# A change to a kernel

A Trainium2 kernel in raw Bass. Each change is traced through the code before it is run; then its result is given, and at the end why.

## The inputs

From the reference program:

~~~python
D_MODEL = 1024
BATCH = 1
SEQ = 2048
DEPTH = 1
D_MIX = D_MODEL
D_RET = D_MIX // 2
D_POOL = D_MIX - D_RET
RET_HEADS = 8
RET_HEAD_DIM = D_RET // RET_HEADS
RET_CHUNK = 128
ROPE_BASE = 10000.0
POOL_WINDOWS = (2, 4, 8, 16)
POOL_GROUPS = len(POOL_WINDOWS)
POOL_GROUP_DIM = D_POOL // POOL_GROUPS
D_IN_PROJ = 4 * D_RET + D_POOL
N_EXPERTS = 32
TOP_K = 4
D_EXPERT = D_MODEL
SWIGLU_LIMIT = 7.0
SWIGLU_ALPHA = 1.702
PLE_DIM = 256
NORM_EPS = 1e-5
GN_EPS = 1e-5
D_MIX_2 = D_MODEL
ATTN_WIDTH = D_MIX_2 // 2
SSM_WIDTH = D_MIX_2 - ATTN_WIDTH
QK_NOPE_DIM = 128
QK_ROPE_DIM = 64
V_HEAD_DIM = 128
N_ATTN_HEADS = ATTN_WIDTH // V_HEAD_DIM
Q_RANK = D_MODEL // 4
KV_RANK = D_MODEL // 8
ROPE_THETA = 10000.0
Q_BLOCK = 128
SSM_GROUP_CH = 16
SSM_GROUPS = SSM_WIDTH // SSM_GROUP_CH
SSM_STATE = 64
DT_MIN = 1e-3
DT_MAX = 1e-1
EPS = 1e-6
SPLITS = (Q_RANK, KV_RANK, QK_ROPE_DIM, ATTN_WIDTH, SSM_WIDTH, SSM_WIDTH)
D_IN = sum(SPLITS)
_drawn_inputs = setup_inputs
def setup_inputs(seed=0):
    out = dict(first_inputs(seed))
    for name, value in second_inputs(seed + 1).items():
        if name != "x":
            out[name + "_2"] = value
    return out
def setup_inputs(seed=0):
    import zlib
    import numpy as np
    out = dict(_drawn_inputs(seed))
    spreads = {}
    factors = {'expert_b_gate_up': 4.244,
     'expert_b_down': 3.424,
     'norm_ple_w': 37.163,
     's5_lam_re_2': 200.0,
     'b_glu_2': 8.0,
     's5_lam_im_2': 30.176,
     's5_log_dt_2': 31.552,
     's5_b_re_2': 41.736,
     's5_b_im_2': 42.016,
     's5_c_re_2': 41.368,
     's5_c_im_2': 41.968}
    for name, (base, spread) in spreads.items():
        noise = np.random.default_rng([zlib.crc32(name.encode()), seed]).standard_normal(out[name].shape)
        drawn = base * np.exp(spread * noise) if base else spread * noise
        out[name] = __import__('jax').numpy.asarray(drawn.astype(out[name].dtype))
    for name, factor in factors.items():
        out[name] = (out[name] * factor).astype(out[name].dtype)
    return out
~~~

## The kernel

This version passes the check below. Parts that the changes do not touch are left out, as marked.

~~~python
from contextlib import ExitStack
import math
import numpy as np
import concourse.bass as bass
from concourse import mybir
F32 = mybir.dt.float32
I32 = mybir.dt.int32
U32 = mybir.dt.uint32
ALU = mybir.AluOpType
ACT = mybir.ActivationFunctionType
AX = mybir.AxisListType.X
P = 128
SEQ, D = 2048, 1024
TILES = SEQ // P
KD = D // P
BANK = 512
D_RET, HEADS, HD = 512, 8, 64
# ... lines 18 to 40 left out
    def link(self, ins):
        self.n += 1
        ins.then_inc(self.sem, 1)
        self.eng.wait_ge(self.sem, self.base + self.n)
# ... lines 45 to 67 left out
def rsqrt(dve, ch, y, x, t, done=None):
# ... lines 69 to 89 left out
OUT_FIRST, OUT_LAST = 8, 16
# ... lines 91 to 95 left out
def mixer_phase(nc, I, S):
    with ExitStack() as ctx:
        sb = lambda name, shape, dt=F32: ctx.enter_context(nc.sbuf_tensor(name, shape, dt))
        pb = lambda name, w: ctx.enter_context(nc.psum_tensor(name, [P, w], F32))
# ... lines 100 to 125 left out
        before = sb("before", [P, P])
# ... lines 127 to 189 left out
        SC = pb("SC", 2 * BANK)
        KV = pb("KV", BANK)
        Y = pb("Y", BANK)
        first_banks = [PJ[0], PJ[1], KV, Y, SC]
# ... lines 194 to 225 left out
        def _(sp):
            def load_x(t):
                sp.dma_start(x_sb[:, t % 3, :], x_t[t]).then_inc(s[f"x_in{t % 3}"], 16)
            def load_raw_in(h):
                if h > 3:
                    sp.wait_ge(s["lo_made"], h - 3)
                k, cols = h // 2, slice(h % 2 * HW, h % 2 * HW + HW)
# ... lines 233 to 273 left out
            def load_piece(t, j):
# ... lines 275 to 286 left out
                else:
                    m = j - OUT_FIRST
                    part, half, pair = m // 4, m % 4 // 2, m % 2
                    if part == 0:
                        sp.dma_start(slots[slot], S["w_out_rows"][2 * half + pair]).then_inc(arrived, 16)
                    else:
                        rows = I["w_out"][0, 2 * pair * P:(2 * pair + 2) * P, half * BANK:(half + 1) * BANK]
# ... lines 294 to 359 left out
        def _(pool):
# ... lines 361 to 372 left out
            for h in range(HEADS):
                half = slice(HD * (h % 2), HD * (h % 2) + HD)
                ch.link(pool.memset(chunk_decay[half, h // 2:h // 2 + 1], math.exp(P * LOG_GAMMA[h])))
# ... lines 376 to 382 left out
            def body(t):
                pool.wait_ge(s["pos_done"], t + 1)
                pool.sem_inc(s["slots_seen"], 1)
# ... lines 386 to 394 left out
            pool.sem_inc(s["lists_seen"], 1)
# ... lines 396 to 402 left out
        def _(act):
# ... lines 404 to 412 left out
            def copy_c(t, part):
                if part == 0:
                    act.wait_ge(s["pl_ps"], t + 1)
                    act.activation(catT[:, 4:8, :], SC[:, 0:BANK], ACT.Copy).then_inc(s["cat_ready"], 1)
                else:
                    act.wait_ge(s["ret_ps"], t + 1)
                    for k in range(4):
                        last = act.activation(catT[:, k, :], SC[:, BANK + k * P:BANK + (k + 1) * P], ACT.Copy, scale=gain_out[:, k:k + 1])
# ... lines 421 to 457 left out
            def body(t, par, has_prev, has_next):
# ... lines 459 to 466 left out
                act.activation(qT[:, :, :], SC[:, 0:BANK], ACT.Copy)
                act.activation(kT[:, :, :], SC[:, BANK:], ACT.Copy).then_inc(s["qkT_sb"], 1)
# ... lines 469 to 496 left out
                for n, done in enumerate(("h_half", "h_done")):
                    cols = slice(n * BANK, (n + 1) * BANK)
# ... lines 499 to 506 left out
                act.activation(hnT[:, 0:4, :], SC[:, 0:BANK], ACT.Copy).then_inc(s["hn_sb_done"], 1)
                act.activation(hnT[:, 4:8, :], SC[:, BANK:], ACT.Copy).then_inc(s["hn_sb_done"], 1)
            def high_in(h):
                k, cols = h // 2, slice(h % 2 * HW, h % 2 * HW + HW)
# ... lines 511 to 519 left out
            for h in range(HEADS):
                for n in range(2):
                    high_in(2 * h + n)
                half = slice(HD * (h % 2), HD * (h % 2) + HD)
                act.activation(decay[:, place_of(h), :], ahead[:, :], ACT.Exp, scale=LOG_GAMMA[h])
                act.activation(zeta[:, h:h + 1], back[:, :], ACT.Exp, scale=LOG_GAMMA[h])
                last = act.activation(xi[half, h // 2, :], step1[half, :], ACT.Exp, scale=LOG_GAMMA[h])
# ... lines 527 to 536 left out
        def _(dve):
# ... lines 538 to 553 left out
            def windows():
# ... lines 555 to 566 left out
                dve.sem_inc(s["dve_setup"], 1)
# ... lines 568 to 572 left out
            def low_in(h):
                k, cols = h // 2, slice(h % 2 * HW, h % 2 * HW + HW)
# ... lines 575 to 611 left out
            def body(t, par, has_prev, has_next):
# ... lines 613 to 676 left out
                for n, done in enumerate(("h_half", "h_done")):
                    cols = slice(n * BANK, (n + 1) * BANK)
# ... lines 679 to 760 left out
        def _(pe):
# ... lines 762 to 767 left out
            def arrived(half, c, j, skipped=0):
                n = c * PIECES + j - skipped
                pe.wait_ge(s[f"ring_in{n % SLOTS_IN}"], half * (16 * 2 * PIECES // SLOTS_IN) + 16 * (n // SLOTS_IN + 1))
                return n % SLOTS_IN
            def project(t, n, half, c):
# ... lines 773 to 776 left out
                out, cols = PJ[n % 2][:, :], slice(n * BANK, (n + 1) * BANK)
# ... lines 778 to 782 left out
                for two in range(2):
                    low = low_slot(arrived(half, c, (2 * n if n < 4 else OUT_LAST) + two))
# ... lines 785 to 794 left out
            def project_out(part, n, half, c, skipped):
                out, first, j = TR[:, n * BANK:(n + 1) * BANK], 4 * (1 - part), OUT_FIRST + 4 * part + 2 * n
                for pair in range(2):
                    rows = out_slot(arrived(half, c, j + pair, skipped))
# ... lines 799 to 834 left out
            def body(t, has_prev, has_next, has_two):
                par, half, c, skipped = t % 2, t // 2, t % 2, 0 if has_next else OUT_FIRST
                if has_next:
                    project(t + 1, 0, half, c)
# ... lines 839 to 849 left out
                for j in range(2 * PAIRS):
                    src = rot[:, 2 * j:2 * j + 2, :, :].rearrange("p h two f -> p h (two f)")
                    mm = pe.transpose(SC[:, j * P:(j + 1) * P], src, ident[:, :])
                mm.then_inc(s["qk_ps"], 1)
                if has_next:
                    project(t + 1, 1, half, c)
# ... lines 856 to 860 left out
                for h in range(HEADS):
                    rows = slice(HD * (h % 2), HD * (h % 2) + HD)
# ... lines 863 to 878 left out
                if has_next and has_prev:
                    project(t + 1, 2, half, c)
# ... lines 881 to 885 left out
                for g in range(GROUPS):
                    ug = slice(2 * BANK + g * P, 2 * BANK + (g + 1) * P)
                    pe.matmul(SC[:, g * P:(g + 1) * P], vgu[:, 1 - par, ug], band_prev[:, g, :],
                              start=True, stop=False)
                    mm = pe.matmul(SC[:, g * P:(g + 1) * P], vgu[:, par, ug],
# ... lines 891 to 904 left out
                if has_next:
                    project(t + 1, 3, half, c)
                pe.wait_ge(s["cat_ready"], t * 2 + 1)
                project_out(0, 0, half, c, skipped)
# ... lines 909 to 913 left out
                for a in range(PAIRS):
                    mm = pe.transpose(SC[:, BANK + a * P:BANK + (a + 1) * P], ret[:, 2 * a:2 * a + 2, :].rearrange("p h e -> p (h e)"), ident[:, :])
                mm.then_inc(s["ret_ps"], 1)
                project_out(0, 1, half, c, skipped)
# ... lines 918 to 921 left out
                project_out(1, 0, half, c, skipped)
                project_out(1, 1, half, c, skipped)
                if has_next:
                    project(t + 1, 4, half, c)
# ... lines 926 to 929 left out
                for k in range(KD):
                    mm = pe.transpose(SC[:, k * P:(k + 1) * P], hn_sb[:, k * P:(k + 1) * P], ident[:, :])
# ... lines 932 to 940 left out
            for k in range(KD):
# ... lines 942 to 944 left out
                for n, bank in enumerate(first_banks):
                    cols = slice(n * BANK, (n + 1) * BANK)
# ... lines 947 to 979 left out
A_PARTS = (slice(0, 4), slice(4, 6), slice(6, 8))
# ... lines 981 to 987 left out
        mm = pe.matmul(out, short(k), w_low(k), start=False, stop=(k == last))
# ... lines 989 to 991 left out
def expert_phase(nc, I, S):
    with ExitStack() as ctx:
        sb = lambda name, shape, dt=F32: ctx.enter_context(nc.sbuf_tensor(name, shape, dt))
        pb = lambda name, w: ctx.enter_context(nc.psum_tensor(name, [P, w], F32))
# ... lines 996 to 1018 left out
        names = """ident_ready rows_free ids_free ids_seen xT_ps x_hi_ready x_ready bg_in0 bg_in1 bg_in2
# ... lines 1020 to 1053 left out
        def place(m):
            c, k0, k1 = UNITS[m]
            return c, slice(k0, k1), stage[:, m % STAGES, 0:k1 - k0, :]
# ... lines 1057 to 1081 left out
        def _(pool):
            ch = Chain(pool, s["pool_chain"])
            make_identity(pool, ch, ident[:, :], s["ident_ready"])
            def gather(slot, g, n):
# ... lines 1086 to 1089 left out
                pool.sem_inc(s["rows_free"], 1)
                pool.wait_ge(s["ids_in"], g * 32 + 32)
                pool.sem_inc(s["ids_seen"], 1)
# ... lines 1093 to 1095 left out
                pool.sem_inc(s["ids_free"], 1)
# ... lines 1097 to 1109 left out
        def _(act):
            def bias(i, c):
                e = read(act, "order", i, E - 1)
                cols = slice(c * BANK, (c + 1) * BANK)
# ... lines 1114 to 1214 left out
            act.sem_inc(s["y_stored"], 16)
# ... lines 1216 to 1231 left out
            act.sem_inc(s["y_seen"], 1)
        @block.vector
        def _(dve):
            ch = Chain(dve, s["dve_chain"])
            dve.sem_inc(s["gu_taken"], 1)
            dve.sem_inc(s["y_taken"], 1)
# ... lines 1238 to 1250 left out
            def gates(e, g, c, n=P):
# ... lines 1252 to 1257 left out
                cols = slice(c * BANK, (c + 1) * BANK)
# ... lines 1259 to 1265 left out
                dve.sem_inc(s["gu_taken"], 1)
# ... lines 1267 to 1270 left out
            def take_y(e, g, n=P):
                assert ch.n == (3 * GU_CHUNKS if n == P else EXPERT_LINKS - 1), ch.n
                if n == P:
                    dve.sem_inc(s["dve_chain"], EXPERT_LINKS - ch.n)
# ... lines 1275 to 1352 left out
            def last(e, g, n):
                if n is None:
                    for c, work in enumerate((row_starts, experts_of_rows, rows_of_pairs)):
                        gates(e, g, c)
                        dve.sem_inc(s["low_free"], 1)
# ... lines 1358 to 1362 left out
                    dve.sem_inc(s["low_free"], 1)
# ... lines 1364 to 1403 left out
        def _(pe):
# ... lines 1405 to 1424 left out
            def short_of(out, bf, c, ks, n):
                for k in ks:
                    rows = slice(k % 2 * n, k % 2 * n + n)
# ... lines 1428 to 1483 left out
            pe.sem_inc(s["xT_ps"], 1)
            pe.wait_ge(s["ident_ready"], 1)
# ... lines 1486 to 1488 left out
Q_RANK, KV_RANK, ROPE_D, ATTN_W, SSM_W = 256, 128, 64, 512, 512
Z_COLS = Q_RANK + KV_RANK + ROPE_D + ATTN_W + 2 * SSM_W
Z_KV, Z_KR, Z_GA = Q_RANK, Q_RANK + KV_RANK, Q_RANK + KV_RANK + ROPE_D
# ... lines 1492 to 1508 left out
def inv_rms(dve, ch, y, total, t, count, eps, done=None):
# ... lines 1510 to 1512 left out
def combine_phase(nc, I, S):
    with ExitStack() as ctx:
        sb = lambda name, shape, dt=F32: ctx.enter_context(nc.sbuf_tensor(name, shape, dt))
        pb = lambda name, w: ctx.enter_context(nc.psum_tensor(name, [P, w], F32))
# ... lines 1517 to 1563 left out
        names = """gain_ple_in gain_pre_in gain_final_in ident_ready gate_scaled gate_hi gate_lo pp_loaded hT_hi_ready proj_hi proj_lo y_seen y_used h_loaded h2_done hT_ps hT_sb
# ... lines 1565 to 1634 left out
        def _(pool):
            ch = Chain(pool, s["pool_chain"])
            make_identity(pool, ch, ident[:, :], s["ident_ready"])
            def gather(t, par, has_prev):
                if has_prev:
                    pool.wait_ge(s["y_used"], t)
                    pool.sem_inc(s["y_seen"], 1)
                ch.link(pool.tensor_copy(slots[par][:, :], S["pos"][:, bass.ds(t * TOPK, TOPK)]))
                pool.sem_inc(s["y_seen"], 1)
# ... lines 1644 to 1647 left out
                pool.sem_inc(s["y_seen"], 1)
# ... lines 1649 to 1772 left out
        def _(dve):
# ... lines 1774 to 1786 left out
            def add_rows(t, par):
# ... lines 1788 to 1795 left out
                dve.sem_inc(s["y_used"], 1)
                dve.sem_inc(s["h2_done"], 1)
# ... lines 1798 to 1878 left out
            def steps():
# ... lines 1880 to 1887 left out
                dve.sem_inc(s["ang_ready"], 1)
# ... lines 1889 to 1930 left out
            def into_states(eighths):
                for n in eighths:
                    d, r = n // 4, n % 2
                    qs, shape = slice(n // 2 * EIGHT, (n // 2 + 1) * EIGHT), [P, EIGHT, T, GC]
# ... lines 1935 to 1960 left out
        def _(pe):
            pe.wait_ge(s["ident_ready"], 1)
# ... lines 1963 to 1972 left out
            def gate(t, halves=(0, 1)):
# ... lines 1974 to 1980 left out
                for n in halves:
                    out, cols = G[:, n * BANK:(n + 1) * BANK], slice(n * BANK, (n + 1) * BANK)
# ... lines 1983 to 2026 left out
A_HEADS, NOPE, VD = 4, 128, 128
QH = NOPE + ROPE_D
# ... lines 2029 to 2061 left out
FIRST_WORDS = 2 * A_HEADS * QH + A_HEADS * (NOPE + VD) + 3 + TILES * (RANK + ROPE_D)
# ... lines 2063 to 2072 left out
def first_of_attention(shared):
    at, views = 0, []
    for words in (2 * A_HEADS * QH, A_HEADS * (NOPE + VD), 2, 1, TILES * RANK, TILES * ROPE_D):
# ... lines 2076 to 2080 left out
def states_phase(nc, I, S):
    with ExitStack() as ctx:
# ... lines 2083 to 2114 left out
        names = """c_in u_in0 u_in1 skip_in ident_ready c_ps C_ready u_ps u_sb u_by_group0 u_by_group1 G_ready
# ... lines 2116 to 2128 left out
        def out_tables(dve, ch, d, part):
            qs = slice(d * QS + part * part_g, d * QS + (part + 1) * part_g)
            shape = [P, part_g, SLOTS, GC]
            order = slice(None, None, -1 if d else 1)
# ... lines 2133 to 2143 left out
        def _(sp):
# ... lines 2145 to 2164 left out
            for dst, cols in ((z_c, slice(Z_KV, Z_KR)), (z_kr, slice(Z_KR, Z_ATTN))):
# ... lines 2166 to 2171 left out
        def _(pool):
            ch = Chain(pool, s["pool_chain"])
            make_identity(pool, ch, ident[:, :], s["ident_ready"])
# ... lines 2175 to 2178 left out
        def _(act):
# ... lines 2180 to 2195 left out
            for n in range(4):
# ... lines 2197 to 2199 left out
                for g2 in range(2):
                    hp = slice(NS * g2, NS * g2 + NS)
# ... lines 2202 to 2210 left out
            for n in range(16):
                act.wait_ge(s["w_ps"], n + 1)
                d, first = n // 8, n % 8 // 2 * 8 + n % 2
                src, gs = PS[w_bank(n // 2, n % 2)][0:GC, :].rearrange("p (g m) -> p g m", g=4), slice(first, first + 7, 2)
# ... lines 2215 to 2220 left out
        def _(dve):
            ch = Chain(dve, s["dve_chain"])
            tt = lambda out, a, b, op: dve.tensor_tensor(out, a, b, op)
            for n in range(16):
                if n == 4:
# ... lines 2226 to 2232 left out
                    dve.sem_inc(s["angles_ready"], 1)
# ... lines 2234 to 2245 left out
            for d in range(2):
                for part in range(4):
                    out_tables(dve, ch, d, part)
                dve.sem_inc(s["G_ready"], 1)
# ... lines 2250 to 2264 left out
        def _(pe):
            pe.wait_ge(s["ident_ready"], 1)
# ... lines 2267 to 2285 left out
                    pe.wait_ge(s["C_ready"], 1)
                if b == 0:
                    pe.wait_ge(s[f"u_by_group{a}"], 1)
                for g in range(4):
                    src = u_perm[a][:, 4 * b + g, :, :].rearrange("p s h -> p (s h)")
                    mm = pe.transpose(PS[u_bank(n)][:, g * P:(g + 1) * P], src, ident[:, :])
                mm.then_inc(s["u_ps"], 1)
            pe.wait_ge(s["u_sb"], 16)
            for q in range(DQ):
                if q > 3:
                    pe.wait_ge(s["s_act"], q - 3)
                for g2 in range(2):
                    for r in range(2):
                        mm = pe.matmul(PS[q % 4][NS * g2:NS * g2 + NS, r * CHUNKS:(r + 1) * CHUNKS],
                                       A1[:, q, r, NS * g2:NS * g2 + NS], U[:, 2 * (q % QS) + g2, :], start=True, stop=True)
                mm.then_inc(s["s_ps"], 1)
            pe.wait_ge(s["s_act"], DQ)
            for n in range(0, 16, 2):
                d = n // 8
                pe.wait_ge(s["G_ready"], d + 1)
                if n > 3:
                    pe.wait_ge(s["w_sb"], n - 2)
                for g in range(4):
                    q = d * QS + n % 8 // 2 * 4 + g
                    for r in range(2):
                        for g2 in range(2):
                            hp = slice(NS * g2, NS * g2 + NS)
                            mm = pe.matmul(PS[w_bank(n // 2, g2)][0:GC, g * P:(g + 1) * P], b_bar[hp, r, q, :],
                                           G[hp, q, r, d * GC:(d + T) * GC], start=(r == 0), stop=(r == 1))
                mm.then_inc(s["w_ps"], 2)
def attention_phase(nc, I, S):
    with ExitStack() as ctx:
        sb = lambda name, shape, dt=F32: ctx.enter_context(nc.sbuf_tensor(name, shape, dt))
        pb = lambda name, w: ctx.enter_context(nc.psum_tensor(name, [P, w], F32))
        sem = lambda name: ctx.enter_context(nc.semaphore(name))
        w_uq, w_ukv, _, _, z_c, z_kr = first_of_attention(S["shared"])
        at = 4 * DQ
        def held(*shape):
            nonlocal at
            words = math.prod(shape)
            view = S["beside"][:, at:at + words]
            at += words
            if len(shape) == 1:
                return view
            names = "abc"[:len(shape)]
            return view.rearrange(f"p ({' '.join(names)}) -> p {' '.join(names)}", **dict(zip(names, shape)))
        w_uqT = held(2, A_HEADS, P)
        w_ukT = held(A_HEADS, P)
        c_hi = sb("ckv_hi", [P, SEQ], F32R)
        c_lo = sb("ckv_lo", [P, SEQ], BF16)
        kr_hi = sb("kr_hi", [P, SEQ], F32R)
        kr_lo = sb("kr_lo", [P, SEQ], BF16)
        qn_lo = sb("qn_lo", [P, 2, A_HEADS, P], F32R)
        qn_bf = sb("qn_bf", [P, 2, A_HEADS, P], BF16)
        w_abs = sb("w_abs", [P, 2, A_HEADS, RANK])
        ident = held(P)
        cos, sin = S["cos"], S["sin"]
        zqT = sb("zqT", [P, 2, SEQ])
        qn_hi = sb("qn_hi", [P, 2, A_HEADS, P], F32R)
        qr2 = sb("qr2", [P, A_HEADS, 2, ROPE_D])
        qr_hl = sb("qr_hl", [P, 2, A_HEADS, P], F32R)
        qr_bf = sb("qr_bf", [P, 2, A_HEADS, P], BF16)
        probs = S["probs"]
        z_q = probs[:, :, :].rearrange("p two (t d) -> p (two t) d", d=Q_RANK)
        probsT = S["shared"][:, FIRST_WORDS:FIRST_WORDS + 4 * BANK].rearrange("p (n c) -> p n c", n=4)
        kr2 = probsT[:, :, :].rearrange("p n (t two d) -> p (n t) two d", two=2, d=ROPE_D)
        outs = held(4, BANK)
        kr_t = [outs[:, n, :].rearrange("p (t f) -> p t f", f=ROPE_HALF) for n in range(4)]
        oT = outs[:, 0, :]
        o_sb = outs[:, 1:3, :]
        qr_t = [outs[:, 3, n * P:(n + 1) * P].rearrange("p (h f) -> p h f", f=ROPE_HALF) for n in range(4)]
        ntop = sb("ntop4", [P, 2])
        sums = sb("sums", [P, 2, A_HEADS])
        recip = sb("recip", [P, A_HEADS])
        X, lr2, li2 = S["X"], S["lr2"], S["li2"]
        scan = sb("scan", [P, 3, 2 * RUNS * DQ])
        kept, turned, carry = (scan[:, n, :].rearrange("p (d n r q) -> p d n r q", d=2, n=RUNS, r=2) for n in range(3))
        rest = S["shared"][:, FIRST_WORDS + 4 * BANK:FIRST_WORDS + 4 * BANK + 8 * DQ].rearrange("p (n r q) -> p n r q", n=4, r=2)
        st, run_lr, run_li = [rest[:, n] for n in range(2)], rest[:, 2], rest[:, 3]
        SC = pb("SC4", 4 * BANK)
# ... lines 2366 to 2372 stand in the diff
        ctx.enter_context(nc.allow_non_contiguous_dma(reason="gains, a word per partition"))
        ctx.callback(clear_semaphores, nc, s)
        block = ctx.enter_context(nc.Block())
        attn_t = S["attn"].rearrange("(t p) d -> t p d", p=P)
        c_rows = lambda kt: z_c[:, kt, :]
        @block.sync
        def _(sp):
            sp.wait_ge(S["lags_stored"], 16)
            for k in range(T):
                sp.dma_start(S["toep"][k * GC:(k + 1) * GC],
                             S["lags"][:, :, (T - 1 - k) * GC:(2 * T - 1 - k) * GC]).then_inc(s["toep_made"], 16)
            def store(t, par):
                sp.wait_ge(s["o_done"], t + 1)
                sp.sem_inc(s["o_seen"], 1)
                if t > 0:
                    sp.wait_ge(s["o_stored"], t * 16)
                sp.dma_start(attn_t[t], o_sb[:, par, :]).then_inc(s["o_stored"], 16)
            for t in range(TILES):
                store(t, t % 2)
            sp.wait_ge(s["toep_made"], 16 * T)
            sp.wait_ge(s["o_stored"], 16 * TILES)
        def scan_states(pool, ch):
            tt = pool.tensor_tensor
            fwd, bwd = slice(0, QS), slice(QS, DQ)
            views = (X[:, 1:CHUNKS + 1, :, fwd].rearrange("p (n i) r q -> p n i r q", i=RUN),
                     X[:, 0:CHUNKS, :, bwd].rearrange("p (n i) r q -> p n i r q", i=RUN))
            def at(side, i):
                return views[side][:, :, i if side == 0 else RUN - 1 - i, :, :]
            def times(factor, side, runs):
                return factor[:, :, (fwd, bwd)[side]].unsqueeze(1).to_broadcast([P, runs, 2, QS])
            def advance(old, new, runs, extra):
                for d in range(2):
                    tt(kept[:, d, 0:runs], old[d], times(lr2, d, runs), ALU.mult)
                for d in range(2):
                    last = tt(turned[:, d, 0:runs], old[d], times(li2, d, runs), ALU.mult)
                ch.link(last)
                if extra is not None:
                    for d in range(2):
                        last = tt(kept[:, d, 0:runs], kept[:, d, 0:runs], extra[d], ALU.add)
                    ch.link(last)
                for d in range(2):
                    last = tt(new[d], kept[:, d, 0:runs], turned[:, d, 0:runs, ::-1, :], ALU.add)
                ch.link(last)
            for i in range(1, RUN):
                old, new = [[at(d, i + n) for d in range(2)] for n in (-1, 0)]
                advance(old, new, RUNS, new)
            pool.tensor_copy(run_lr[:, :, :], lr2[:, :, :])
            ch.link(pool.tensor_copy(run_li[:, :, :], li2[:, :, :]))
            for n in range(RUN.bit_length() - 1):
                ch.link(tt(st[0][:, :, :], run_lr[:, :, :], run_lr[:, :, :], ALU.mult))
                ch.link(tt(st[1][:, :, :], run_li[:, :, :], run_li[:, :, :], ALU.mult))
                ch.link(tt(run_li[:, :, :], run_li[:, :, :], run_lr[:, :, :], ALU.mult))
                ch.link(pool.tensor_scalar(run_li[:, :, :], run_li[:, :, :], 2.0, None, ALU.mult))
                ch.link(tt(run_lr[:, :, :], st[0][:, :, :], st[1][:, :, :], ALU.subtract))
            for n in range(1, RUNS):
                ends = [[views[0][:, n + m, RUN - 1, :, :] for m in (-1, 0)],
                        [views[1][:, RUNS - 1 - m - n, 0, :, :] for m in (-1, 0)]]
                sides = (fwd, bwd)
                for d in range(2):
                    tt(st[0][:, :, sides[d]], ends[d][0], run_lr[:, :, sides[d]], ALU.mult)
                for d in range(2):
                    last = tt(st[1][:, :, sides[d]], ends[d][0], run_li[:, :, sides[d]], ALU.mult)
                ch.link(last)
                for d in range(2):
                    last = tt(st[0][:, :, sides[d]], st[0][:, :, sides[d]], ends[d][1], ALU.add)
                ch.link(last)
                for d in range(2):
                    last = tt(ends[d][1], st[0][:, :, sides[d]], st[1][:, ::-1, sides[d]], ALU.add)
                ch.link(last)
            into = [carry[:, d, 0:RUNS - 1] for d in range(2)]
            before = (views[0][:, 0:RUNS - 1, RUN - 1, :, :], views[1][:, 1:RUNS, 0, :, :])
            for d in range(2):
                last = pool.tensor_copy(into[d], before[d])
            ch.link(last)
            for i in range(RUN - 1):
                advance(into, into, RUNS - 1, None)
                for d in range(2):
                    runs = at(d, i)[:, 1:RUNS] if d == 0 else at(d, i)[:, 0:RUNS - 1]
                    last = tt(runs, runs, into[d], ALU.add)
                ch.link(last)
        @block.gpsimd
        def _(pool):
# ... lines 2455 to 2462 stand in the diff
        @block.scalar
        def _(act):
            act.wait_ge(s["wT_ps"], 1)
            for k in range(2):
                act.activation(w_uqT[:, k, :, :], PT[k][:, :], ACT.Copy)
            act.activation(w_ukT[:, :, :], O[:, :], ACT.Copy).then_inc(s["wT_sb"], 1)
            act.wait_ge(S["lags_stored"], 16)
            for g in range(QUADS):
                cols = slice(g * BANK, (g + 1) * BANK)
                for i, dst, bank in ((0, c_hi[:, cols], 1), (1, zqT[:, 0, cols], 2), (3, kr_hi[:, cols], 0)):
                    act.wait_ge(s["zT_ps"], 4 * g + i + 1)
                    act.activation(dst, SC[:, bank * BANK:(bank + 1) * BANK], ACT.Copy).then_inc(s["zT_act"], 1)
                if g == 0:
                    act.wait_ge(s["abs_ps"], 1)
                    for k, bank in enumerate((Q, O)):
                        act.activation(w_abs[:, k, :, :], bank[:, :], ACT.Copy).then_inc(s["abs_sb"], 1)
            def copy_qn(t, par):
                act.wait_ge(s["qn_ps"], t + 1)
                act.activation(qn_hi[:, par, :, :], Q[:, :], ACT.Copy).then_inc(s["qn_hi_ready"], 1)
                act.wait_ge(s["qn_hi_ready"], t + 1)
                act.activation(qn_bf[:, par, :, :], qn_hi[:, par, :, :], ACT.Copy).then_inc(s["qn_ready"], 1)
# ... lines 2484 to 2491 stand in the diff
                               accum_out=sums[:, par, h:h + 1]).then_inc(s["exp_done"], 1)
            def latent_out(t):
                act.wait_ge(s["oT_ps"], t + 1)
                act.activation(oT, O[:, :], ACT.Copy).then_inc(s["oT_sb"], 1)
            def body(t, par, has_prev, has_next):
                for h in range(A_HEADS):
                    u = t * A_HEADS + h
                    if h == 0 and has_prev:
                        latent_out(t - 1)
                    for j in range(2):
                        act.wait_ge(s["pt_ps"], u * 4 + (j + 1))
                        act.activation(probsT[:, j, :], PT[j][:, :], ACT.Copy).then_inc(s["pt_act"], 1)
                    if h == 2 and has_next:
                        copy_qr(t + 1, 1 - par)
                    if h < A_HEADS - 1:
                        exps(u + 1, par, h + 1)
                    elif has_next:
                        exps(u + 1, 1 - par, 0)
# ... lines 2510 to 2516 stand in the diff
                body(t, t % 2, t > 0, t < TILES - 1)
            latent_out(TILES - 1)
        @block.vector
        def _(dve):
            ch = Chain(dve, s["dve_chain"])
            dve.wait_ge(S["z_keys_in"], 32)
            twice = lambda ap, n: ap[:, :, :].unsqueeze(2).to_broadcast([P, n, 2, ROPE_HALF])
            x1, x2 = z_kr[:, :, 0:ROPE_HALF], z_kr[:, :, ROPE_HALF:]
            dve.tensor_tensor(kr_t[0][:, :, :], x1, cos[:, :, :], ALU.mult)
            dve.tensor_tensor(kr_t[1][:, :, :], x2, sin[:, :, :], ALU.mult)
            dve.tensor_tensor(kr_t[2][:, :, :], x1, sin[:, :, :], ALU.mult)
            ch.link(dve.tensor_tensor(kr_t[3][:, :, :], x2, cos[:, :, :], ALU.mult))
            dve.tensor_tensor(kr2[:, :, :, 0:ROPE_HALF], twice(kr_t[0], TILES), twice(kr_t[1], TILES), ALU.subtract)
            dve.tensor_tensor(kr2[:, :, :, ROPE_HALF:], twice(kr_t[2], TILES), twice(kr_t[3], TILES), ALU.add).then_inc(s["kr2_ready"], 1)
            dve.wait_ge(S["lags_stored"], 16)
            for g in range(QUADS):
                cols = slice(g * BANK, (g + 1) * BANK)
                dve.wait_ge(s["zT_act"], 3 * g + 1)
                dve.tensor_tensor(c_lo[:, cols], SC[:, BANK:2 * BANK], c_hi[:, cols], ALU.subtract).then_inc(s["zT_dve"], 1)
                dve.wait_ge(s["zT_ps"], 4 * g + 3)
                dve.tensor_copy(zqT[:, 1, cols], SC[:, 3 * BANK:4 * BANK]).then_inc(s["zT_dve"], 1)
                dve.wait_ge(s["zT_act"], 3 * g + 3)
                dve.tensor_tensor(kr_lo[:, cols], SC[:, 0:BANK], kr_hi[:, cols], ALU.subtract).then_inc(s["zT_dve"], 1)
            def low_qn(t, par):
                dve.wait_ge(s["qn_hi_ready"], t + 1)
                dve.tensor_tensor(qn_lo[:, par, :, :], Q[:, :].rearrange("p (h c) -> p h c", h=A_HEADS), qn_hi[:, par, :, :],
                                  ALU.subtract).then_inc(s["qn_ready"], 1)
            def rope_q(t):
                dve.wait_ge(s["qr_ps"], t + 1)
                q = Q[:, 0:A_HEADS * ROPE_D].rearrange("p (h two f) -> p h two f", h=A_HEADS, two=2)
                shape = [P, A_HEADS, ROPE_HALF]
                c_t, s_t = (ap[:, t, :].unsqueeze(1).to_broadcast(shape) for ap in (cos, sin))
                dve.tensor_tensor(qr_t[0][:, :, :], q[:, :, 0, :], c_t, ALU.mult)
                dve.tensor_tensor(qr_t[1][:, :, :], q[:, :, 1, :], s_t, ALU.mult)
                dve.tensor_tensor(qr_t[2][:, :, :], q[:, :, 0, :], s_t, ALU.mult)
                ch.link(dve.tensor_tensor(qr_t[3][:, :, :], q[:, :, 1, :], c_t, ALU.mult))
                dve.tensor_tensor(qr2[:, :, :, 0:ROPE_HALF], twice(qr_t[0], A_HEADS), twice(qr_t[1], A_HEADS), ALU.subtract)
                dve.tensor_tensor(qr2[:, :, :, ROPE_HALF:], twice(qr_t[2], A_HEADS), twice(qr_t[3], A_HEADS),
                                  ALU.add).then_inc(s["qr2_ready"], 1)
            def low_qr(t, par):
                dve.wait_ge(s["qr_hi_ready"], t + 1)
                lower = qr_hl[ROPE_D:P, par, :, :]
                dve.tensor_tensor(lower, Q[ROPE_D:P, :].rearrange("p (h c) -> p h c", h=A_HEADS), lower, ALU.subtract).then_inc(s["qr_ready"], 1)
            def maxima(u, h):
                dve.wait_ge(s["sc_ps"], u + 1)
                dve.tensor_reduce(ntop[:, h % 2:h % 2 + 1], SC[:, :], AX, ALU.min).then_inc(s["max_done"], 1)
            def normed(t, par, reused):
                dve.wait_ge(s["o_ps"], t + 1)
                if reused:
                    dve.wait_ge(s["o_stored"], t * 16 - 16)
                ch.link(dve.reciprocal(recip[:, :], sums[:, par, :]))
                dve.tensor_tensor(o_sb[:, par, :].rearrange("p (h e) -> p h e", h=A_HEADS), Q[:, :].rearrange("p (h e) -> p h e", h=A_HEADS),
                                  recip[:, :].unsqueeze(2).to_broadcast([P, A_HEADS, VD]), ALU.mult).then_inc(s["o_done"], 1)
            def body(t, par, has_prev, has_next, reused):
                for h in range(A_HEADS):
                    u = t * A_HEADS + h
                    if h < A_HEADS - 1 or has_next:
                        maxima(u + 1, (h + 1) % A_HEADS)
                    if h == 0 and has_prev:
                        normed(t - 1, 1 - par, reused)
                    if h == 2 and has_next:
                        low_qr(t + 1, 1 - par)
                    for j in (2, 3):
                        dve.wait_ge(s["pt_ps"], u * 4 + (j + 1))
                        dve.tensor_copy(probsT[:, j, :], PT[j % 2][:, :]).then_inc(s["pt_dve"], 1)
                    if h == 0 and has_next:
                        low_qn(t + 1, 1 - par)
                    if h == 1 and has_next:
                        rope_q(t + 1)
            low_qn(0, 0)
            rope_q(0)
            low_qr(0, 0)
            maxima(0, 0)
            for t in range(TILES):
                body(t, t % 2, t > 0, t < TILES - 1, t > 2)
            normed(TILES - 1, 1, True)
        @block.tensor
        def _(pe):
            pe.wait_ge(s["ident_ready"], 1)
            for k in range(2):
                for h in range(A_HEADS):
                    pe.transpose(PT[k][:, h * P:(h + 1) * P], w_uq[:, k, h, 0:NOPE], ident[:, :])
            for h in range(A_HEADS):
                mm = pe.transpose(O[:, h * P:(h + 1) * P], w_ukv[:, h, 0:NOPE], ident[:, :])
            mm.then_inc(s["wT_ps"], 1)
            def absorb():
                pe.wait_ge(s["wT_sb"], 1)
                for k, bank in enumerate((Q, O)):
                    for h in range(A_HEADS):
                        mm = pe.matmul(bank[:, h * P:(h + 1) * P], w_uqT[:, k, h, :], w_ukT[:, h, :], start=True, stop=True)
                mm.then_inc(s["abs_ps"], 1)
            pe.wait_ge(S["z_keys_in"], 32)
            pe.wait_ge(S["z_queries_in"], 16 * QUADS)
            for g in range(QUADS):
                for i, bank in enumerate((1, 2, 3, 0)):
                    if i == 3 and g == 0:
                        absorb()
                        pe.wait_ge(s["kr2_ready"], 1)
                    if g > 0 and i != 2:
                        pe.wait_ge(s["zT_act"], 3 * (g - 1) + (1, 2, 0, 3)[i])
                    if g > 0 and i != 1:
                        pe.wait_ge(s["zT_dve"], 3 * (g - 1) + (1, 0, 2, 3)[i])
                    for j in range(4):
                        t = 4 * g + j
                        src = (c_rows(t), z_q[:, t, 0:P], z_q[:, t, P:2 * P], kr2[:, t, :, :].rearrange("p two d -> p (two d)"))[i]
                        mm = pe.transpose(SC[:, bank * BANK + j * P:bank * BANK + (j + 1) * P], src, ident[:, :])
                    mm.then_inc(s["zT_ps"], 1)
            def q_nope(t):
                tok = slice(t * P, (t + 1) * P)
                for h in range(A_HEADS):
                    for k in range(2):
                        mm = pe.matmul(Q[:, h * P:(h + 1) * P], w_abs[:, k, h, :], zqT[:, k, tok], start=(k == 0), stop=(k == 1))
                mm.then_inc(s["qn_ps"], 1)
            def q_rope(t):
                tok = slice(t * P, (t + 1) * P)
                pe.wait_ge(s["qn_ready"], t * 2 + 2)
                for k in range(2):
                    mm = pe.matmul(Q[:, 0:A_HEADS * ROPE_D], zqT[:, k, tok], w_uq[:, k, :, NOPE:], start=(k == 0), stop=(k == 1))
                mm.then_inc(s["qr_ps"], 1)
            def q_turn(t):
                pe.wait_ge(s["qr2_ready"], t + 1)
                for h in range(A_HEADS):
                    mm = pe.transpose(Q[:, h * P:(h + 1) * P], qr2[:, h, :, :].rearrange("p two d -> p (two d)"), ident[:, :])
                mm.then_inc(s["qrT_ps"], 1)
            def unabsorb(t):
                pe.wait_ge(s["oT_sb"], t + 1)
                if t < TILES - 1:
                    pe.wait_ge(s["qr_ready"], 2 * t + 4)
                for h in range(A_HEADS):
                    mm = pe.matmul(Q[:, h * VD:(h + 1) * VD], oT[:, h * P:(h + 1) * P], w_ukv[:, h, NOPE:], start=True, stop=True)
                mm.then_inc(s["o_ps"], 1)
            def scores(t, par, h):
                if h == 0:
                    pe.wait_ge(s["qn_ready"], t * 2 + 2)
                    pe.wait_ge(s["qr_ready"], t * 2 + 2)
                if t > 0 or h > 0:
                    pe.wait_ge(s["exp_done"], t * A_HEADS + h)
                for c in range(4):
                    cols = slice(c * BANK, (c + 1) * BANK)
                    pe.matmul(SC[:, cols], qn_hi[:, par, h, :], c_hi[:, cols], start=True, stop=False)
# ... lines 2657 to 2663 stand in the diff
                    u = t * A_HEADS + h
                    if h < A_HEADS - 1:
                        scores(t, par, h + 1)
                    elif has_next:
                        scores(t + 1, 1 - par, 0)
                    pe.wait_ge(s["exp_done"], u + 1)
                    def turn(j):
                        for kt in range(4 * j, 4 * j + 4):
                            mm = pe.transpose(PT[j % 2][:, kt % 4 * P:(kt % 4 + 1) * P],
                                              probs[:, h % 2, kt * P:(kt + 1) * P], ident[:, :])
                        mm.then_inc(s["pt_ps"], 1)
                    def apply(j, h=h, u=u):
                        if j < 2:
                            pe.wait_ge(s["pt_act"], u * 2 + (j + 1))
                        else:
                            pe.wait_ge(s["pt_dve"], u * 2 + (j - 1))
                        for kt in range(4 * j, 4 * j + 4):
                            mm = pe.matmul(O[:, h * P:(h + 1) * P], c_rows(kt), probsT[:, j, kt % 4 * P:(kt % 4 + 1) * P],
                                           start=(kt == 0), stop=(kt == TILES - 1))
                        return mm
                    turn(0)
                    if u > 0:
                        pe.wait_ge(s["pt_dve"], u * 2)
                    turn(1)
                    if h == 0 and has_prev:
                        unabsorb(t - 1)
                    if h > 0:
                        apply(3, h - 1, u - 1)
                    if h == 2 and has_next:
                        q_turn(t + 1)
                    apply(0)
                    turn(2)
                    apply(1)
                    turn(3)
                    apply(2)
                    if h == A_HEADS - 1:
                        apply(3).then_inc(s["oT_ps"], 1)
                    if h == 0 and has_next:
                        if has_prev:
                            pe.wait_ge(s["o_done"], t)
                        q_nope(t + 1)
                    if h == 1 and has_next:
                        q_rope(t + 1)
            pe.wait_ge(s["zT_act"], 3 * QUADS)
            pe.wait_ge(s["zT_dve"], 3 * QUADS)
            pe.wait_ge(s["abs_sb"], 2)
            q_nope(0)
            q_rope(0)
            q_turn(0)
            scores(0, 0, 0)
            for t in range(TILES):
                body(t, t % 2, t > 0, t < TILES - 1)
            unabsorb(TILES - 1)
def outputs_phase(nc, I, S):
    with ExitStack() as ctx:
        sb = lambda name, shape, dt=F32: ctx.enter_context(nc.sbuf_tensor(name, shape, dt))
        sem = lambda name: ctx.enter_context(nc.semaphore(name))
        X = S["X"]
        U = S["shared"][:, :].rearrange("p (g c) -> p g c", g=GS)
        G = sb("G2", [P, DQ, 2, SLOTS * GC])
        toep = on_stage(S["stage"], 0, GS * P).rearrange("p (g c) -> p g c", g=GS)
        y_rows = S["y_rows"]
        ident = sb("ident52", [P, P])
        yT = [on_stage(S["stage"], GS * P + n * 2 * CHUNKS, 2 * CHUNKS).rearrange("p (g c) -> p g c", g=2) for n in range(2)]
        PS = [ctx.enter_context(nc.psum_tensor(f"PO{n}", [P, BANK], F32)) for n in range(8)]
        parts = len(OUT_PARTS)
        names = """ident_ready y_ps yt_act yt_dve yt_ps y_act y_dve pool_chain""".split()
        s = {n: sem("t_" + n) for n in names}
        part_in = [sem(f"t_part_in{n}") for n in range(parts)]
        ctx.enter_context(nc.allow_non_contiguous_dma(reason="a part of the groups' tables"))
        ctx.callback(clear_semaphores, nc, {**s, **{f"part{n}": x for n, x in enumerate(part_in)}})
        block = ctx.enter_context(nc.Block())
        def turned_back(eng, n, a):
            src = PS[4 + 2 * (n % 2) + a][:, 0:2 * P].rearrange("c (g s h) -> c g s h", g=2, s=T)
            dst = y_rows[:, a, :, 2 * GC * n:2 * GC * (n + 1)].rearrange("c s (g h) -> c g s h", g=2)
            if a == 0:
                return eng.activation(dst, src, ACT.Copy)
            return eng.tensor_copy(dst, src)
        @block.sync
        def _(sp):
            for k, (a, b) in enumerate(OUT_PARTS):
                for d in range(2):
                    qs = slice(d * QS + a, d * QS + b)
                    sp.dma_start(G[:, qs, :, :], S["g_aside"][:, qs, :, :]).then_inc(part_in[k], 16)
                gs = slice(2 * a, 2 * b)
# ... lines 2749 to 2757 left out
        def _(pool):
            make_identity(pool, Chain(pool, s["pool_chain"]), ident[:, :], s["ident_ready"])
# ... lines 2760 to 2784 left out
        def _(pe):
# ... lines 2786 to 2795 left out
            pe.wait_ge(s["ident_ready"], 1)
            for n in range(QS):
# ... lines 2798 to 2806 left out
                for d in range(2):
                    q = d * QS + n
                    for r in range(2):
                        for g2 in range(2):
                            hp = slice(NS * g2, NS * g2 + NS)
# ... lines 2812 to 2827 left out
def output_phase(nc, I, S):
    with ExitStack() as ctx:
        sb = lambda name, shape, dt=F32: ctx.enter_context(nc.sbuf_tensor(name, shape, dt))
        pb = lambda name, w: ctx.enter_context(nc.psum_tensor(name, [P, w], F32))
# ... lines 2832 to 2875 left out
        names = """post_in out_in1 out_in2 out_in3 ident_ready w_high w_low a_loaded g_loaded x_loaded y_sq_ready poly_ready tanh_y_ready gelu_ready gT_ps g_hi_ready gT_sb gl_ps
# ... lines 2877 to 2885 left out
        def _(sp):
# ... lines 2887 to 2889 left out
            def load_g(t, par):
                sp.wait_ge(s["g_loaded"], t * 32)
                for n, cols in enumerate((slice(Z_GA, Z_U), slice(Z_GS, Z_COLS))):
# ... lines 2893 to 2895 left out
            def store(t, par):
                sp.wait_ge(s["out_ready"], t + 1)
                sp.sem_inc(s["out_seen"], 1)
# ... lines 2899 to 2938 left out
        def _(pool):
            make_identity(pool, Chain(pool, s["pool_chain"]), ident[:, :], s["ident_ready"])
        @block.scalar
        def _(act):
# ... lines 2943 to 2959 left out
            def high_glu(n):
                ks = slice(2 * n, 2 * n + 2)
# ... lines 2962 to 3019 left out
        def _(dve):
# ... lines 3021 to 3075 left out
            def low_glu(n):
                ks = slice(2 * n, 2 * n + 2)
# ... lines 3078 to 3130 left out
        def _(pe):
            pe.wait_ge(s["ident_ready"], 1)
            def body(t, par, has_prev, has_this, reused):
# ... lines 3134 to 3151 left out
                if has_prev:
# ... lines 3153 to 3157 left out
                    for n in range(2):
                        cols = slice(n * BANK, (n + 1) * BANK)
# ... lines 3160 to 3175 left out
        S = {
            "keep": ctx,
            "pos": sb("pos", [P, TILES * TOPK], I32),
            "gates": sb("gates", [P, TILES * TOPK], F32),
            "order": sb("order", [P, E], I32),
            "starts": sb("starts", [P, E + 1], I32),
# ... lines 3182 to 3250 left out
~~~

## The check

Each version is built for the chip and then run in the instruction-level simulator with its race detector on. The run must end, and the outputs must be finite and agree with the reference within bounds. A version can fail by a data race, a semaphore race, a deadlock, NaN or inf, wrong values, a read of memory that it has not written, or a refusal by the build. The simulator fills memory that was never written with NaN and refuses most reads of bytes that still belong to an earlier tile.

## Change 1, to the kernel above

~~~diff
--- before.py
+++ after.py
@@ -2366,7 +2366,7 @@
         PT = [pb("PT0", BANK), pb("PT1", BANK)]
         Q = pb("Q4", BANK)
         O = pb("O4", BANK)
-        names = """toep_made ident_ready bf_zeroed wT_ps wT_sb abs_ps abs_sb kr2_ready zT_ps zT_act zT_dve
+        names = """toep_made ident_ready wT_ps wT_sb abs_ps abs_sb kr2_ready zT_ps zT_act zT_dve
             qn_ps qn_hi_ready qn_ready qr_ps qr2_ready qrT_ps qr_hi_ready qr_ready sc_ps max_done exp_done
             pt_ps pt_act pt_dve oT_ps oT_sb o_ps o_done o_seen o_stored dve_chain pool_chain started""".split()
         s = {n: sem("a_" + n) for n in names}
@@ -2455,8 +2455,6 @@
             ch = Chain(pool, s["pool_chain"])
             make_identity(pool, ch, ident[:, :], s["ident_ready"])
             pool.wait_ge(s["ident_ready"], 1)
-            ch.link(pool.memset(qr_bf[ROPE_D:P, :, :, :], 0.0))
-            pool.sem_inc(s["bf_zeroed"], 1)
             pool.wait_ge(s["zT_dve"], 3 * QUADS)
             pool.sem_inc(s["started"], 1)
             scan_states(pool, ch)
@@ -2484,8 +2482,7 @@
             def copy_qr(t, par):
                 act.wait_ge(s["qrT_ps"], t + 1)
                 act.activation(qr_hl[:, par, :, :], Q[:, :], ACT.Copy).then_inc(s["qr_hi_ready"], 1)
-                act.wait_ge(s["qr_hi_ready"], t + 1)
-                act.activation(qr_bf[0:ROPE_D, par, :, :], qr_hl[0:ROPE_D, par, :, :], ACT.Copy).then_inc(s["qr_ready"], 1)
+                act.activation(qr_bf[:, par, :, :], Q[:, :], ACT.Copy).then_inc(s["qr_ready"], 1)
             def exps(u, par, h):
                 act.wait_ge(s["max_done"], u + 1)
                 act.activation(probs[:, h % 2, :], SC[:, :], ACT.Exp, scale=-1.0, bias=ntop[:, h % 2:h % 2 + 1],
@@ -2510,7 +2507,6 @@
                     if h == 0 and has_next:
                         copy_qn(t + 1, 1 - par)
             copy_qn(0, 0)
-            act.wait_ge(s["bf_zeroed"], 1)
             copy_qr(0, 0)
             exps(0, 0, 0)
             for t in range(TILES):
@@ -2657,7 +2653,10 @@
                     pe.matmul(SC[:, cols], qn_lo[:, par, h, :], c_hi[:, cols], start=False, stop=False)
                     pe.matmul(SC[:, cols], qr_hl[:, par, h, :], kr_hi[:, cols], start=False, stop=False)
                     pe.matmul(SC[:, cols], qn_bf[:, par, h, :], c_lo[:, cols], start=False, stop=False)
-                    mm = pe.matmul(SC[:, cols], qr_bf[:, par, h, :], kr_lo[:, cols], start=False, stop=True)
+                for c in range(4):
+                    cols = slice(c * BANK, (c + 1) * BANK)
+                    half = slice(c % 2 * ROPE_D, (c % 2 + 1) * ROPE_D)
+                    mm = pe.matmul(SC[:, cols], qr_bf[half, par, h, :], kr_lo[half, cols], start=False, stop=True)
                 mm.then_inc(s["sc_ps"], 1)
             def body(t, par, has_prev, has_next):
                 for h in range(A_HEADS):
~~~

### Trace

1. The hunks, in order.
 - Names: `bf_zeroed` leaves the semaphore list.
 - Pool: `ch.link(pool.memset(qr_bf[ROPE_D:P, ...], 0.0))` and its `sem_inc` go.
 - ACT `copy_qr`: the wait on `qr_hi_ready` goes. The second activation now writes `qr_bf[:, par, :, :]` (128 partitions, bf16) from PSUM `Q[:, :]`, where it wrote 64 partitions from SBUF `qr_hl`.
 - ACT start: the wait on `bf_zeroed` goes.
 - PE `scores`: the `qr_bf` by `kr_lo` matmul moves to a second loop over c, with K=64 halves, rows 0-63 for even c and 64-127 for odd c, into SC banks 0 to 3.

2. Is any use of `bf_zeroed` left? The printed incrementer was the pool and the printed waiter was ACT, and both are deleted. Nothing else in the attention phase names it. The remaining pool instructions, `wait_ge(s["ident_ready"], 1)` and then the `zT_dve` wait, do not depend on the memset. One link fewer on `ch` shifts later link values by one, but `link` waits at `self.base + self.n`, counted as it goes, so the chain stays consistent.

3. Who writes `qr_bf` rows 64-127 before PE reads them? The new activation covers all partitions of slot `par`, and `copy_qr(0, 0)` runs before the first exp. `scores(0, 0, 0)` waits `qr_ready >= 2`. For t=0 the two increments are ACT's on the `qr_bf` copy and DVE's in `low_qr(0, 0)`, so 2 means both. For t=1 the wait is 4 and for t=15 it is 32. One engine could supply two of the increments only by running ahead to the next t, but the next q_turn on PE follows work that depends on `scores` for this t. No unwritten bytes are read.

4. Are the values right? `qr2` holds each rope vector twice (`unsqueeze(2)` with a broadcast of 2), so the transposed Q has rows 64-127 equal to rows 0-63. `kr2` is doubled the same way, and `kr_lo[:, cols]` is written on all 128 partitions from `SC[:, 0:BANK] - kr_hi`. So bf16(q) by `kr_lo` over either half gives the same 64-term product. Earlier, rows 64-127 of `qr_bf` were zero, so a single half was counted; now each c also counts one half. Rounding Q straight to bf16, in place of `qr_hl` to bf16, differs by at most a double rounding on a tiny correction term. The values agree.

5. Are the new operands legal? `qr_bf[half, par, h, :]` is [64, 128] bf16 and `kr_lo[half, cols]` is [64, 512] bf16. Both start at partition 0 for c=0 and c=2, and at 64 for c=1 and c=3, which are permitted row positions. Each output is one 2 KiB bank. The activation reads fp32 PSUM and writes bf16 SBUF, which ScalarE may do.

6. Do the K=64 matmuls collide on a bank? The Trainium skill's page "PSUM — Partial Sum Buffer" says writes from different row tiles may not meet in one bank and quadrant. Run by hand: c=0 is row half 0, bank 0; c=1 is half 1, bank 1; c=2 is half 0, bank 2; c=3 is half 1, bank 3. No bank gets both halves. The preceding full-height matmul is c=3's `qn_bf` into bank 3, with three new matmuls between it and the new c=3. The groups stay open across four separate banks, and `start=True` in one clears only that bank's bits. `sc_ps` is incremented on the last mm, c=3; the TensorE page says matmuls start and end in program order, even across row tiles, so this increment covers c=0 to c=2.

7. Is Q overwritten while ACT's new read is in flight? After `copy_qr(t+1)`, the next PE writer of Q is `unabsorb(t)`, which waits `qr_ready >= 2*t + 4`: both increments for t+1, including the one on the new activation. For t=0 work, `q_nope(1)` follows `scores(0, 0, 0)`, which waited for 2. PE writes against this read are ordered.

8. Does the dropped `qr_hi_ready` wait on ACT leave a hazard on `qr_hl`? ACT no longer reads `qr_hl`, and DVE's in-place subtract in `low_qr` waits for `qr_hi_ready`, which the first activation increments on completion. SBUF contents are ordered.

9. What do ACT and DVE do on Q at the same time? DVE:
 `dve.wait_ge(s["qr_hi_ready"], t + 1)` then `tensor_tensor(lower, Q[ROPE_D:P, :]..., lower, ALU.subtract)`.
 ACT:
 `activation(qr_hl[...], Q[:, :], ...).then_inc(s["qr_hi_ready"], 1)` then `activation(qr_bf[:, par, :, :], Q[:, :], ...)`.
 For t=0: the first activation ends, `qr_hi_ready` becomes 1, and DVE is released to read Q rows 64-127. ACT's next instruction is already queued with no wait and reads Q rows 0-127. Both stream 512 columns per partition of the single bank of Q, in quadrants 2 and 3. At about 0.8 ns per element on ACT and 1 ns on DVE, each lasts hundreds of nanoseconds from nearly the same moment.

10. Could something order them? The only semaphore between the two is `qr_hi_ready`, raised before the second read. `qr_ready` is raised by both after their reads, and neither waits on it before reading. DVE could be late: at t=0 it reaches `low_qr(0, 0)` straight after `rope_q(0)`, and that result had to exist before `q_turn(0)`, so DVE is idle there. In later tiles `low_qr(t + 1, ...)` comes at h=2 after `maxima`, which may shift it, but no order is enforced.

11. Does read against read matter? The same PSUM page states that ScalarE-read with VectorE-read on one bank and quadrant raises a collision, with wrong data for the readers. In the old text ACT's second copy read `qr_hl[0:ROPE_D]` in SBUF, so Q had one reader at a time; `copy_qn` still builds `qn_bf` from `qn_hi` while `low_qn` reads Q. The new line breaks that separation for `copy_qr` at every t from 0 to 15.

12. Weighing: the memset removal, the counts, the halves and the row tiles hold. The one fault found is the unordered double read of Q's bank, met first at t=0 in `copy_qr(0, 0)` against `low_qr(0, 0)`. The forecast is a PSUM bank conflict reported as a race; the remaining doubt is whether the check flags two readers.

Verdict before the run: it fails with a data race (chance of passing: 20 in 100).

### Result

The version failed with a data race.

~~~text
PsumBankConflict: PSUM bank conflict (core 0): DVE READ(Q4) and the earlier Activation READ(Q4) both use PSUM bank 6, partitions 64-95, and nothing orders them: the earlier instruction is Activation instruction #2823 and engine DVE is only synchronized with Activation instructions through #2822.
Prior Instruction I-19470 : ACT Activation out=[dt.bfloat16@qr_bf_set:[[1024, 128], [1, 512]]] in=[dt.float32@Q4_set:[[512, 128], [1, 512]], 0, 1, 0] func=ActivationFunctionType.Copy  update:S[a_qr_ready]++1
Current Instruction I-20038 : DVE TensorTensor wait:S[a_qr_hi_ready]>=1 out=[dt.float32r@qr_hl_set+65536:[[1024, 64], [1, 512]]] in=[dt.float32@Q4_set+32768:[[512, 64], [1, 512]], dt.float32r@qr_hl_set+65536:[[1024, 64], [1, 512]]] op=AluOpType.subtract  update:S[a_qr_ready]++1
~~~

## Trying a fix

Steps 9 to 11 found it: Activation #2823 (I-19470) is the new `qr_bf` read of Q4; DVE's I-20038 waits `a_qr_hi_ready`, which covers only #2822. The repair can raise it after both ACT reads; swapping the copies does so without another semaphore.

~~~diff
--- before.py
+++ after.py
@@ -2482,6 +2482,6 @@
             def copy_qr(t, par):
                 act.wait_ge(s["qrT_ps"], t + 1)
+                act.activation(qr_bf[:, par, :, :], Q[:, :], ACT.Copy).then_inc(s["qr_ready"], 1)
                 act.activation(qr_hl[:, par, :, :], Q[:, :], ACT.Copy).then_inc(s["qr_hi_ready"], 1)
-                act.activation(qr_bf[:, par, :, :], Q[:, :], ACT.Copy).then_inc(s["qr_ready"], 1)
             def exps(u, par, h):
                 act.wait_ge(s["max_done"], u + 1)
~~~

ACT runs its queue in order, so `qr_hi_ready` now follows both reads of Q, and DVE starts its read after them. `qr_ready` still gains two per tile, DVE's increment last, so `scores` and `unabsorb` see all of `qr_bf` and `qr_hl` written. No space or count changes. The remaining risk is a fault hidden behind this one, most likely in the half-height matmuls, whose banks the trace found disjoint. Chance of passing: 88 in 100.

The patched version passed the check.

The pass confirms that the new order satisfies the check and that the values agree with `qr_bf` copied straight from `Q`; the patched version was not run on a chip. The patch cures the fault: DVE is released by the later of ACT's two reads. Raising `qr_hi_ready` after both reads was one repair and not the only one: a further wait that orders ACT's `qr_bf` read and DVE's read would also do. It gives up the overlap of `low_qr` with the bf16 copy and keeps all of the change. No other printed place needs the same mending.

## Why change 1 failed

The deciding rule is in the Trainium skill's page "PSUM — Partial Sum Buffer": a ScalarE read and a VectorE read of one bank and quadrant collide, though neither writes. Before the change the second activation read `qr_hl[0:ROPE_D]`, in SBUF and disjoint from the rows that DVE rewrites. A chip would be harmed when the reads overlap, which is likely here: error 1004 and wrong data for the readers (not run).

The trace in hindsight. Steps 9 to 11 decided it: the pair of reads, the single semaphore raised before the second one, and the page's read-against-read rule. Recounted against the code, these hold: `qr_ready` of 2, 4 and 32 for t of 0, 1 and 15, `2*t + 4` in `unabsorb`, and three matmuls between the last full-height write of bank 3 and its half-height write. The failing run settles the doubt left in step 12, whether two readers are flagged: they are. The patched version keeps the memset removal, the split K=64 halves and the copy straight from `Q` to bf16. Its pass therefore bears out steps 2 to 6 as far as the simulator shows, the values of step 4 included.

To carry over. When a copy's source moves from SBUF to a PSUM bank, list every other engine whose use of that bank and quadrant, read or write, nothing orders against the copy; a ScalarE read and a VectorE read of the same bank and quadrant need an order too.
